# A change to a kernel

A Trainium2 kernel in raw Bass. Each change is traced through the code before it is run; then its result is given, and at the end why.

## The inputs

From the reference program:

~~~python
D_MODEL = 1024
BATCH = 1
SEQ = 1024
DEPTH = 1
M_WIDTH = D_MODEL
M_HEADS = 4
M_HEAD_DIM = M_WIDTH // M_HEADS
M_CHUNK = 128
CONV_WIDTH = 4
A_GROUPS = ((128, 1), (512, 4), (2048, 16))
N_GROUPS = 3
A_HEADS_PER_GROUP = 4
A_HEAD_DIM = 128
A_OUT_WIDTH = A_HEADS_PER_GROUP * A_HEAD_DIM
A_QKV_WIDTH = N_GROUPS * A_OUT_WIDTH
A_BLOCK = 128
ROPE_DIM = A_HEAD_DIM // 4
ROPE_THETA = 500000.0
NORM_EPS = 1e-6
NEG_INF = -1e30
IN_SPLITS = (M_WIDTH, M_WIDTH, M_WIDTH, M_WIDTH, M_WIDTH, 2 * M_HEADS, A_QKV_WIDTH, A_QKV_WIDTH, A_QKV_WIDTH, A_OUT_WIDTH, D_MODEL, D_MODEL)
IN_WIDTH = 5 * M_WIDTH + 2 * M_HEADS + 3 * A_QKV_WIDTH + A_OUT_WIDTH + 2 * D_MODEL
kernel_name = 'hybrid_mlstm_dilated_attn_block'
_drawn_inputs = setup_inputs
def setup_inputs(seed: int = 0) -> dict:
    key = jax.random.key(seed)
    ks = jax.random.split(key, 12)
    f32 = jnp.float32
    nrm = jax.random.normal
    x = nrm(ks[0], (BATCH, SEQ, D_MODEL), f32)
    pre_norm_w = 1.0 + 0.05 * nrm(ks[1], (DEPTH, D_MODEL), f32)
    w_in = nrm(ks[2], (DEPTH, D_MODEL, IN_WIDTH), f32) * D_MODEL ** -0.5
    b_if = jnp.concatenate([0.1 * nrm(ks[3], (DEPTH, M_HEADS), f32), jnp.linspace(3.0, 6.0, M_HEADS, dtype=f32)[None, :] + 0.1 * nrm(ks[4], (DEPTH, M_HEADS), f32)], axis=-1)
    conv_w = nrm(ks[5], (DEPTH, CONV_WIDTH, 2 * M_WIDTH), f32) * CONV_WIDTH ** -0.5
    conv_b = 0.01 * nrm(ks[6], (DEPTH, 2 * M_WIDTH), f32)
    m_norm_w = 1.0 + 0.05 * nrm(ks[7], (DEPTH, M_WIDTH), f32)
    w_proj_m = nrm(ks[8], (DEPTH, M_WIDTH, D_MODEL), f32) * M_WIDTH ** -0.5
    w_proj_a = nrm(ks[9], (DEPTH, A_OUT_WIDTH, D_MODEL), f32) * A_OUT_WIDTH ** -0.5
    w_out = nrm(ks[10], (DEPTH, D_MODEL, D_MODEL), f32) * D_MODEL ** -0.5
    post_norm_w = 1.0 + 0.05 * nrm(ks[11], (DEPTH, D_MODEL), f32)
    return {'x': x, 'pre_norm_w': pre_norm_w, 'w_in': w_in, 'b_if': b_if, 'conv_w': conv_w, 'conv_b': conv_b, 'm_norm_w': m_norm_w, 'w_proj_m': w_proj_m, 'w_proj_a': w_proj_a, 'w_out': w_out, 'post_norm_w': post_norm_w}
def setup_inputs(seed=0):
    import zlib
    import numpy as np
    out = dict(_drawn_inputs(seed))
    spreads = {}
    factors = {'conv_b': 8.0}
    for name, (base, spread) in spreads.items():
        noise = np.random.default_rng([zlib.crc32(name.encode()), seed]).standard_normal(out[name].shape)
        drawn = base * np.exp(spread * noise) if base else spread * noise
        out[name] = jnp.asarray(drawn.astype(out[name].dtype))
    for name, factor in factors.items():
        out[name] = (out[name] * factor).astype(out[name].dtype)
    return out
~~~

## The kernel

This version passes the check below. Parts that the changes do not touch are left out, as marked.

~~~python
from contextlib import ExitStack
import numpy as np
import concourse.bass as bass
from concourse import mybir
from concourse.alu_op_type import AluOpType as ALU
ACT = mybir.ActivationFunctionType
AX = mybir.AxisListType
F32 = mybir.dt.float32
F32R = mybir.dt.float32r
BF16 = mybir.dt.bfloat16
P = 128
DM = 1024
S = 1024
KT = DM // P
NT = S // P
MH, MD = 4, 256
# ... lines 17 to 19 left out
DIL = [d for _, d in GROUPS]
assert all(w // d == P for w, d in GROUPS)
EPS = 1e-6
# ... lines 23 to 29 left out
C_ZA = C_VA + NG * AOUT
C_GM = C_ZA + AOUT
# ... lines 32 to 37 stand in the diff
        self.head, self.part, self.tile, self.width = head, part, tile, width
def att_quanta(h):
    out = [Quantum(kind, "T", h, tile=g) for kind in ("va", "ka", "qa") for g in range(NG)]
    return out + [Quantum("za", "T", h)]
def mlstm_quanta(h):
    out = [Quantum("mconv", "T", h, part=p, tile=d) for p in range(2) for d in range(2)]
    out += [Quantum("mo", "N", h, part=i, width=256) for i in range(2)]
    out += [Quantum("mv", "N", h, part=i, width=256) for i in range(2)]
    return out + [Quantum("mz", "T", h, tile=d) for d in range(2)]
def plan():
    quanta, slots = [Quantum("if", "T")], [("start", 0, 0, [0])]
# ... lines 49 to 53 left out
    gates = [Quantum("gate", "T", tile=t, part=p) for p in range(2) for t in range(KT)]
    for name, count in (("att", AH), ("mlstm", MH)):
        for h in range(count):
# ... lines 57 to 62 left out
            for n, k in enumerate(SLOT_QUANTA):
                slots.append((name, h, n, ids[at:at + k]))
# ... lines 65 to 71 stand in the diff
    per_residue = S // DIL[g] // P
    return 2 if per_residue > 1 and n % per_residue else 1
def places(n):
    return (0, key_tiles(0, n), 4)
def hybrid_kernel(nc, x, w_in, w_pm, w_pa, w_out, b_gate, conv_wt, conv_bt, pre_wt, m_wt, post_w,
                  c_ident, c_mask, c_tril, c_rope, out):
    quanta, slots = plan()
# ... lines 79 to 81 left out
    FIRST_PM = index[("pm", 0, 0, 0)]
    FIRST_Y = index[("y", 0, 0, 0)]
    loads = []
    splits_for = {}
    need = {}
    for q in range(NQ):
# ... lines 88 to 93 left out
        mine.append(("w", q))
        splits_for[q] = range(len(loads), len(loads) + len(mine))
# ... lines 96 to 108 stand in the diff
        post_no[i] = sum(z.kind in BY_DVE for z in quanta[:i + 1])
    rope_no = {i: sum(z.kind in ("ka", "qa") for z in quanta[:i + 1]) for i in range(NQ)}
    conv_no = {i: sum(z.kind == "mconv" for z in quanta[:i + 1]) for i in range(NQ)}
# ... lines 112 to 120 stand in the diff
            number(bank_no, ("score", h, n, 0))
            number(bank_no, ("score", h, n, 1))
        for q in last_qs:
            if quanta[q].kind == "va":
# ... lines 125 to 131 stand in the diff
            number(bank_no, ("decay",))
        if kind == "att":
            number(bank_no, ("probT", h, n, 0))
# ... lines 135 to 151 left out
    with ctx:
        at0 = (nc.sbuf_base + 63) // 64 * 64
        A_H = at0
        A_W = A_H + 2 * KT * S * 4
        A_D = A_W + (2 + 2 * WSLOTS) * 4096
        VE = MD + 1
# ... lines 158 to 161 left out
        hhi = at("hhi", [P, KT, S], F32R, A_H)
        hlo = at("hlo", [P, KT, S], F32R, A_H + KT * S * 4)
# ... lines 164 to 177 left out
        x_sb = at("x_sb", [P, NT, DM], F32, A_D)
# ... lines 179 to 187 left out
        y_sb = at("y_sb", [P, NT, DM], F32, A_H)
        x2_sb = at("x2_sb", [P, NT, DM], F32, A_H + NT * DM * 4)
        pw_sb = at("pw_sb", [P, DM], F32, A_D + 2 * KT * 4096)
# ... lines 191 to 207 left out
        ident = small("ident", [P, P], F32)
# ... lines 209 to 214 left out
        prew = small("prew", [P, KT], F32)
# ... lines 216 to 219 left out
        halfneg = small("halfneg", [P, NT], F32)
        ssq = small("ssq", [P, 2 * NT], F32)
# ... lines 222 to 226 left out
        ysq = small("ysq", [P, NT, 4], F32)
        ysum = small("ysum", [P, NT], F32)
        yrs = small("yrs", [P, NT], F32)
        junk = tmp
# ... lines 231 to 241 left out
        pos[0] = end
        assert pos[0] <= nc.sbuf_usable_end, (pos[0], nc.sbuf_usable_end)
# ... lines 244 to 249 stand in the diff
        share_dram = nc.dram_tensor("share_spill", [AH, NG, S], F32).ap()
        def sem(name):
            return ctx.enter_context(nc.semaphore(name))
# ... lines 253 to 258 left out
        hm_out = sem("hm_out")
        ml_out = sem("ml_out")
# ... lines 261 to 269 stand in the diff
        hi_done = sem("hi_done")
        ht_hi = sem("ht_hi")
        evac = sem("evac")
        a_step = sem("a_step")
        x_sq = sem("x_sq")
# ... lines 275 to 284 left out
        sq_done = sem("sq_done")
# ... lines 286 to 288 left out
        x_ms = sem("x_ms")
        x_norm = sem("x_norm")
        bank_free = sem("bank_free")
        f_ready = sem("f_ready")
        rows_ready = sem("rows_ready")
        post = sem("post")
# ... lines 295 to 305 left out
        m_norm = sem("m_norm")
        sum_done = sem("sum_done")
# ... lines 308 to 313 stand in the diff
        m_rs = sem("m_rs")
        y_rs = sem("y_rs")
        block = ctx.enter_context(nc.Block())
        def tcol(t):
            return proj[:, t % 2, :]
        @block.sync
        def _(sp):
            for t in range(NT):
                if t == 1:
                    sp.dma_start(ident[:], c_ident).then_inc(start_in, 16)
# ... lines 324 to 331 left out
            def columns(q):
# ... lines 333 to 344 left out
                if z.kind == "gate":
                    return w_in, (C_GM, C_GA)[p] + t * P
                if z.kind == "pa":
# ... lines 348 to 354 stand in the diff
                    sp.dma_start(ml_dram[h].rearrange("g (n p) c -> p (g n) c", p=P),
                                 ml[:, h % 2].rearrange("p g n c -> p (g n) c")).then_inc(ml_out, 16)
                if at == 4:
                    sp.wait_ge(ml_out, 16 * (h + 1))
                    if h:
                        sp.wait_ge(att_done, h)
# ... lines 361 to 373 left out
            for r, (what, i) in enumerate(loads):
                if r == 0:
                    continue
                if what == "w":
                    for h in range(AH):
                        first = index[("va", h + 2, 0, 0)] if h < AH - 2 else index[("mconv", h - AH + 2, 0, 0)]
                        att_exchange(h, i - first)
                        if i == first + 10:
                            sp.wait_ge(att_done, h + 1)
                            sp.dma_start(att_dram[h * P:(h + 1) * P, :], za_sb[h % 2][:]
                                         ).then_inc(att_out, 16)
                    for h in range(MH):
                        mark = index[("mo", h + 2, 0, 0)] if h < MH - 2 else (
                            index[("gate", 0, 0, 4)] if h == MH - 2 else FIRST_PA - 2)
                        if i == mark:
# ... lines 389 to 398 stand in the diff
                    sp.dma_start(raw[:, slot, 0:k, :], src[:, c:c + P].rearrange("(k p) c -> p k c", p=P)
                                 ).then_inc(raw_in[slot], 16)
                else:
                    if what == "att":
                        sp.wait_ge(att_out, 16 * AH)
                        src = att_dram
                    else:
                        sp.wait_ge(hm_out, 16 * MH)
# ... lines 407 to 415 stand in the diff
            sp.wait_ge(y_out, 16 * NT)
        def raw_wait(eng, r):
            if r == 0:
                eng.wait_ge(if_ready, 1)
# ... lines 420 to 425 stand in the diff
            if what == "w":
                k = AH if quanta[i].kind == "pa" else KT
                return src[:, 0:k, :], whi[:, wslot(i), 0:k, :], wlo[:, wslot(i), 0:k, :]
            flat = src.rearrange("p k c -> p (k c)")
            return (flat, athi[:, i, :], atlo[:, i, :]) if what == "att" else (flat, hmhi[:, i, :], hmlo[:, i, :])
        def split_target_wait(eng, r):
            what, i = loads[r]
            if what == "w":
                if i >= WSLOTS:
                    eng.wait_ge(pe_quantum, chunk_done(i - WSLOTS))
            elif what == "att":
                eng.wait_ge(hm_out, 16 * MH)
            else:
                eng.wait_ge(pe_quantum, FIRST_PA)
        @block.gpsimd
        def _(g):
            nc.gpsimd.memset(raw[:, 0, :, :], 0.0).then_inc(g_ready, 1)
            nc.gpsimd.memset(halfneg[:], -0.5).then_inc(g_ready, 1)
# ... lines 444 to 456 stand in the diff
            for kind, h, n, qs in slots:
                if (kind == "mlstm" and h and n == 0) or (kind == "tail" and n == 0):
                    hp = h - 1 if kind == "mlstm" else MH - 1
# ... lines 460 to 471 stand in the diff
            def work(key):
                i = bank_no[key]
                assert i == fills[0]
                fills[0] += 1
                if i >= 3:
                    pe.wait_ge(bank_free, i - 2)
# ... lines 478 to 485 stand in the diff
                        pe.wait_ge(evac, evac_no[q - 2])
                ws = wslot(q)
                slot = tcol(q)
                if z.form == "T":
                    mhi, mlo, k = hhi, hlo, KT
                    if z.kind == "pa":
                        mhi, mlo, k = athi, atlo, AH
# ... lines 493 to 498 stand in the diff
                                               m[:, kt, half * 512:(half + 1) * 512],
                                               start=(kt == 0 and w is whi and m is mhi),
# ... lines 501 to 521 stand in the diff
                for g in range(NG):
                    if g != 1:
                        b = work(("score", h, n, g // 2))
                    m, place = key_tiles(g, n), places(n)[g] % 4
                    mm = pe.matmul(b[:, place * P:(place + m) * P], qa_sb[h % 2][:, g, n * P:(n + 1) * P],
                                   ka_sb[h % 2][:, g, (n + 1 - m) * P:(n + 1) * P], start=True, stop=True)
                    if g:
                        mm.then_inc(pe_bank, 1)
            def probabilities(h, n):
                pe.wait_ge(p_exp, NG * (NT * h + n + 1))
                count = places(n)[1] + key_tiles(1, n)
# ... lines 533 to 592 left out
            def chunk_end(h, j):
# ... lines 594 to 600 left out
                if j < NT - 1:
                    pe.wait_ge(kw_done, (NT - 1) * h + j + 1)
                    for d in range(2):
                        b = work(("C", h, j, d))
                        pe.matmul(b[:, 0:VE], kw[:, d * P:(d + 1) * P], v[:, j, :],
                                  start=True, stop=True).then_inc(pe_bank, 1)
            def head_output(h):
                pe.wait_ge(m_norm, h + 1)
                for d in range(2):
                    for j2 in range(2):
                        b = work(("hmT", h, d, j2))
                        for i in range(4):
                            mm = pe.transpose(b[:, i * P:(i + 1) * P],
# ... lines 614 to 629 stand in the diff
                    scores(h, n)
                    if n:
# ... lines 632 to 639 left out
                last_qs = qs
                if (kind == "mlstm" and h and n == 1) or (kind == "tail" and n == 1):
# ... lines 642 to 648 stand in the diff
                            b = work(("cols", a, j2))
                            for i in range(4):
                                j = 4 * j2 + i
                                mm = pe.transpose(b[:, i * P:(i + 1) * P], r[:, j * P:(j + 1) * P], ident[:])
                            mm.then_inc(pe_bank, 1)
                    pe.wait_ge(dec_exp, 1)
                    b = work(("decay",))
                    for hh in range(MH):
                        mm = pe.matmul(b[:, hh * NT:(hh + 1) * NT], spread(hh), srow[:, 5, :],
# ... lines 658 to 667 left out
        def _(act):
            steps = [0]
            def step(ins):
                ins.then_inc(a_step, 1)
                steps[0] += 1
                act.wait_ge(a_step, steps[0])
            def hi(r):
                src, h, _ = split_views(r)
                raw_wait(act, r)
                split_target_wait(act, r)
# ... lines 678 to 683 stand in the diff
                slot = tcol(q)
                s = z.head % 2
                if z.kind == "if":
                    ins = nc.scalar.activation(rows[0][:], slot, ACT.Copy)
                elif z.kind in ("va", "ka", "qa"):
                    if z.kind == "qa" and z.head >= 2:
                        act.wait_ge(att_done, z.head - 1)
                    dst = (qa_sb if z.kind == "qa" else ka_sb)[s][:, z.tile, :]
                    ins = nc.scalar.activation(dst.rearrange("p (r u) -> p r u", r=DIL[z.tile]),
# ... lines 693 to 707 left out
                elif z.kind == "mo":
                    ins = nc.scalar.activation(mo_sb[s][:, 4 * z.part:4 * z.part + 4, :],
                                               slot.rearrange("p (n c) -> p n c", c=MD), ACT.Tanh, scale=0.5)
                elif z.kind == "mz":
# ... lines 712 to 715 left out
                    ins = nc.scalar.activation(mz_sb[s][:, z.tile, :], slot, ACT.Tanh, scale=0.5)
                elif z.kind == "gate":
                    dst = (gm_sb, ga_sb)[z.part]
# ... lines 719 to 736 stand in the diff
                                     keep[:, 0:NG * P].rearrange("p (g q) -> p g q", q=P), ACT.Copy
                                     ).then_inc(out_done, 1)
            def late(q):
                z = quanta[q]
                if z.kind == "mconv":
                    n = conv_no[q]
                    act.wait_ge(post, post_no[q])
                    if n > 1:
                        act.wait_ge(silu_done, n - 1)
                    nc.scalar.activation(tmp[:], mqk[z.head % 2][:, z.part, z.tile, :], ACT.Tanh,
                                         scale=(1.0, 16.0)[z.part]).then_inc(tanh_done, 1)
                if z.kind == "pm":
                    act.wait_ge(sum_done, z.tile + 1)
                    nc.scalar.activation(mghi[:, z.tile, :], ga_sb[:, z.tile, :], ACT.Copy,
                                         scale=0.5).then_inc(mg_hi, 1)
            for t in range(NT):
                act.wait_ge(x_in[t], 16)
                if t:
                    act.wait_ge(x_sq, t)
# ... lines 756 to 770 stand in the diff
                    act.wait_ge(max_done, NT * h + n + 1)
                    for g in range(NG):
                        p = prob[:, n % 2, places(n)[g] * P:(places(n)[g] + key_tiles(g, n)) * P]
                        nc.scalar.activation(p, p, ACT.Exp, bias=ml[:, h % 2, g, n, 0:1], scale=ASCALE,
                                             accum_out=ml[:, h % 2, g, n, 1:2]).then_inc(p_exp, 1)
# ... lines 776 to 822 left out
                now, waiting = (qs, []) if kind in ("fill", "tail") else (qs[:-1], qs[-1:])
                for q in qs:
                    take(q)
                    if kind == "mlstm" and n and q == qs[-1]:
                        act.wait_ge(pe_keep, keep_no[("A", h, n)] + 1)
                        act.wait_ge(chunk_ready, NT * h + n)
                        nc.scalar.activation(inter[:], keep[:, 0:VE], ACT.Copy, scale=cols[:, 1, n, h:h + 1]
# ... lines 830 to 836 stand in the diff
                    act.wait_ge(sq_done, NT * h + n)
                    nc.scalar.activation(sq_junk[:], mo_sb[h % 2][:, n, :], ACT.Square,
                                         scale=rden[:, n:n + 1], accum_out=msq[:, n:n + 1]).then_inc(sq_done, 1)
        @block.vector
        def _(dve):
            steps = [0]
            def step(ins):
                ins.then_inc(v_step, 1)
                steps[0] += 1
                dve.wait_ge(v_step, steps[0])
            V = nc.vector
            TS, TT, STT = V.tensor_scalar, V.tensor_tensor, V.scalar_tensor_tensor
            def rope(q):
                z = quanta[q]
                t = (qa_sb if z.kind == "qa" else ka_sb)[z.head % 2][0:32, z.tile, :]
# ... lines 852 to 857 left out
                TT(t, t, tmp[0:32, :], ALU.add).then_inc(rope_done, 1)
                dve.wait_ge(rope_done, rope_no[q])
            def after(q):
# ... lines 861 to 866 stand in the diff
                    dve.wait_ge(pe_quantum, q + 1)
                if z.kind in ("ka", "qa"):
                    rope(q)
                elif z.kind == "za":
                    STT(za_sb[s][:], za_sb[s][:], 1.0, slot, ALU.add, ALU.mult).then_inc(post, 1)
                elif z.kind == "mz":
                    STT(mz_sb[s][:, z.tile, :], mz_sb[s][:, z.tile, :], 1.0, slot, ALU.add, ALU.mult
                        ).then_inc(post, 1)
                elif z.kind == "mv" and z.part == 1:
                    V.memset(mv_sb[s][:, :, MD:VE], 1.0).then_inc(ones_done, 1)
                elif z.kind == "mconv":
# ... lines 878 to 885 left out
                    STT(y, tmp[:], 1.0, y, ALU.add, ALU.mult).then_inc(silu_done, 1)
                elif z.kind == "pa":
                    g = ga_sb[:, z.tile, :]
                    STT(g, g, 1.0, slot, ALU.add, ALU.mult).then_inc(post, 1)
                elif z.kind == "pm":
                    g, a = gm_sb[:, z.tile, :], ga_sb[:, z.tile, :]
                    STT(g, g, 1.0, slot, ALU.add, ALU.mult).then_inc(post, 1)
                    dve.wait_ge(post, post_no[q])
                    TT(a, a, g, ALU.add).then_inc(sum_done, 1)
# ... lines 895 to 900 stand in the diff
                step(V.stream_shuffle(rows[1][:], rows[0][:], [0] * 32))
                step(V.stream_shuffle(rows[2][:], rows[0][:], [1] * 32))
                step(TS(rows[1][:], rows[1][:], bg[:, 0:1], None, ALU.add))
                TS(rows[2][:], rows[2][:], bg[:, 1:2], None, ALU.add).then_inc(f_ready, 1)
# ... lines 905 to 929 left out
            def gate_columns():
                for a in range(4):
                    for j2 in range(2):
                        i = bank_no[("cols", a, j2)]
                        dve.wait_ge(pe_bank, i + 1)
                        V.tensor_copy(cols[:, a, 4 * j2:4 * j2 + 4, :],
                                      bank[i % 3][:].rearrange("p (j h x) -> p j h x", j=4, x=32)[:, :, :, 0]
                                      ).then_inc(bank_free, 1)
                i = bank_no[("decay",)]
                dve.wait_ge(pe_bank, i + 1)
                V.tensor_copy(decay[:].rearrange("p h j -> p (h j)"), bank[i % 3][:, 0:MH * NT]
                              ).then_inc(bank_free, 1)
# ... lines 942 to 975 left out
            def combine_groups(h):
                dve.wait_ge(share_in, 16 * (h + 1))
                dve.wait_ge(out_done, NT * (h + 1))
                dve.wait_ge(post, post_no[index[("za", h, 0, 0)]])
# ... lines 980 to 985 left out
                step(TT(share_sb[:, 0, :], share_sb[:, 0, :], share_sb[:, 2, :], ALU.add))
                STT(z, share_sb[:, 0, :], 0.5, z, ALU.mult, ALU.mult).then_inc(att_done, 1)
            dve.wait_ge(start_in, 16 * NSTART)
# ... lines 989 to 1008 stand in the diff
                step(TS(cw[:, tiles, :], cw[:, tiles, :], f, None, ALU.mult))
                step(TS(cb[:, tiles], cb[:, tiles], f, None, ALU.mult))
            TS(mw[:], mw[:], 0.5, None, ALU.mult).then_inc(cw_ready, 1)
            last_qs = []
            waiting = []
            for kind, h, n, qs in slots:
# ... lines 1015 to 1021 stand in the diff
                if kind == "att":
                    if h >= 2 and n == 0:
                        dve.wait_ge(ml_out, 16 * (h - 1))
                    for g in range(NG):
                        no = bank_no[("score", h, n, g // 2)]
                        dve.wait_ge(pe_bank, no + 1)
                        m, place = key_tiles(g, n), places(n)[g]
                        mask = mask_sb[:, 2 * P:3 * P] if g == 2 else mask_sb[:, (2 - m) * P:2 * P]
                        ins = V.tensor_tensor_reduce(
                            out=prob[:, n % 2, place * P:(place + m) * P],
                            in0=bank[no % 3][:, place % 4 * P:(place % 4 + m) * P], in1=mask,
                            scale=1.0, scalar=-3.0e38, op0=ALU.add, op1=ALU.max, accum_out=pmax[:, g:g + 1])
                        if g:
                            ins.then_inc(bank_free, 1)
                    dve.wait_ge(bank_free, no + 1)
                    TS(ml[:, h % 2, :, n, 0], pmax[:, 0:NG], -ASCALE, None, ALU.mult).then_inc(max_done, 1)
                hp = h - 1 if kind == "att" else AH - 1
                for q in last_qs:
                    z = quanta[q]
                    if z.kind == "va":
                        for j2 in range(2):
                            no = bank_no[("vT", q, j2)]
                            dve.wait_ge(pe_bank, no + 1)
                            V.tensor_copy(va_sb[z.head % 2][:, z.tile, j2 * 512:(j2 + 1) * 512], bank[no % 3][:]
                                          ).then_inc(bank_free, 1)
                last_qs = qs
                if hp >= 0 and (kind == "att" or (kind == "mlstm" and h == 0)):
                    if n == 1:
                        compare_groups(hp)
                    if n == 2:
                        group_shares(hp)
                    if n == 4:
                        combine_groups(hp)
                if kind == "mlstm":
                    c = NT * h + n
                    no = bank_no[("qk", h, n)]
                    dve.wait_ge(pe_bank, no + 1)
                    TT(dmat[:], bank[no % 3][:, P:2 * P], tril[:], ALU.add).then_inc(d_done, 1)
                    dve.wait_ge(e_done, c + 1)
                    TT(wmat[:], bank[no % 3][:, 0:P], emat[:], ALU.mult).then_inc(bank_free, 1)
                for q in waiting:
                    after(q)
                if (kind == "mlstm" and h and n == 0) or (kind == "tail" and n == 0):
                    head_norm(h - 1 if kind == "mlstm" else MH - 1)
# ... lines 1066 to 1071 stand in the diff
                    for b, (first, w) in enumerate(((0, places(n)[1] + key_tiles(1, n)), (4, 1))):
                        no = bank_no[("probT", h, n, b)]
                        dve.wait_ge(pe_bank, no + 1)
                        V.tensor_copy(probT[:, n % 2, first * P:(first + w) * P], bank[no % 3][:, 0:w * P]
                                      ).then_inc(bank_free, 1)
                if kind == "mlstm":
                    no = bank_no[("B", h, n)]
                    dve.wait_ge(pe_bank, no + 1)
# ... lines 1080 to 1092 left out
                    STT(o, o, 1.0, total[:, 0:MD], ALU.add, ALU.mult).then_inc(chunk_ready, 1)
                    dve.wait_ge(chunk_ready, NT * h + n + 1)
                    if n < NT - 1:
                        for d in range(2):
                            no = bank_no[("C", h, n, d)]
                            dve.wait_ge(pe_bank, no + 1)
                            if n:
                                STT(state[:, d, :], state[:, d, :], decay[:, h, n:n + 1], bank[no % 3][:, 0:VE],
# ... lines 1101 to 1116 stand in the diff
    residue = S // DIL[2]
    seen = np.concatenate([key >= query, key <= query,
# ... lines 1119 to 1126 left out
    return np.eye(P, dtype=np.float32), (mask.view(np.uint32) >> 16).astype(np.uint16), tril, rope
# ... lines 1128 to 1155 left out
~~~

## The check

Each version is built for the chip and then run in the instruction-level simulator with its race detector on. The run must end, and the outputs must be finite and agree with the reference within bounds. A version can fail by a data race, a semaphore race, a deadlock, NaN or inf, wrong values, a read of memory that it has not written, or a refusal by the build. The simulator fills memory that was never written with NaN and refuses most reads of bytes that still belong to an earlier tile.

## Change 1, to the kernel above

~~~diff
--- before.py
+++ after.py
@@ -32,6 +32,7 @@
 C_GA = C_GM + DM
 SLOT_QUANTA = (1, 1, 1, 2, 1, 1, 1, 2)
 WSLOTS = 4
+Y_ORDER = ((0, 0), (0, 1), (1, 0), (1, 1), (2, 0), (3, 0), (2, 1), (3, 1))
 class Quantum:
     def __init__(self, kind, form, head=0, part=0, tile=0, width=128):
         self.kind, self.form = kind, form
@@ -65,7 +66,7 @@
                 at += k
     tail = take(gates[10:] + [Quantum("pa", "T", tile=t) for t in range(KT)]
                 + [Quantum("pm", "T", tile=t) for t in range(KT)]
-                + [Quantum("y", "N", tile=c, part=i, width=256) for c in range(4) for i in range(2)])
+                + [Quantum("y", "N", tile=c, part=i, width=256) for c, i in Y_ORDER])
     slots += [("tail", 0, i, [q]) for i, q in enumerate(tail)]
     return quanta, slots
 def key_tiles(g, n):
@@ -96,13 +97,21 @@
         loads += mine
     for q in range(NQ):
         last = q + 1 if quanta[q].width == 256 and quanta[q].part == 0 else q
+        if quanta[q].kind == "y":
+            last = FIRST_Y + 2 * quanta[q].tile + 1
         need[q] = splits_for[last][-1] + 1
+    pool_lo = [sum(what == "w" for what, _ in loads[:r]) for r in range(len(loads) + 1)]
+    dve_lo = [r - n for r, n in enumerate(pool_lo)]
+    def split_after(q):
+        if q == FIRST_Y + 3:
+            return [*splits_for[q + 3], *splits_for[q + 4]]
+        return splits_for[q + 3] if q < FIRST_Y + 3 else ()
     def wslot(q):
         return (q - 1) % WSLOTS
     def chunk_done(q):
         return 1 if q == 0 else 2 * ((q - 1) // 2) + 3
-    BY_ACT = {"if", "va", "ka", "qa", "za", "mconv", "mv", "mo", "mz", "gate", "y"}
-    BY_DVE = {"za", "mconv", "mz", "pa", "pm"}
+    BY_ACT = {"if", "va", "ka", "qa", "za", "mconv", "mv", "mo", "mz", "gate"}
+    BY_DVE = {"za", "mconv", "mz", "pa", "pm", "y"}
     evac_no, post_no = {}, {}
     for i, q in enumerate(quanta):
         evac_no[i] = sum(z.kind in BY_ACT for z in quanta[:i + 1])
@@ -112,9 +121,12 @@
     bank_no, keep_no = {}, {}
     def number(table, key):
         table[key] = len(table)
-    for n2 in range(2):
-        for kt in range(KT):
-            number(bank_no, ("ht", kt, n2))
+    ht_order = [(kt, 0) for kt in range(3)]
+    for kt in range(KT):
+        ht_order += [(kt, 1)] + ([(kt + 3, 0)] if kt + 3 < KT else [])
+    ht_free = {k: i for i, k in enumerate(ht_order)}
+    for i in range(2 * KT):
+        number(bank_no, ("ht", i))
     last_qs = []
     for kind, h, n, qs in slots:
         if kind == "att":
@@ -125,7 +137,7 @@
                 number(bank_no, ("vT", q, 0))
                 number(bank_no, ("vT", q, 1))
         last_qs = qs
-        if kind == "fill" and n == 4:
+        if kind == "fill" and n == 3:
             for a in range(4):
                 for j2 in range(2):
                     number(bank_no, ("cols", a, j2))
@@ -244,6 +256,7 @@
         proj = ctx.enter_context(nc.psum_tensor("proj", [P, 2, 1024], F32))
         bank = [ctx.enter_context(nc.psum_tensor(f"bank{i}", [P, 512], F32)) for i in range(3)]
         keep = ctx.enter_context(nc.psum_tensor("keep", [P, 512], F32))
+        ht_bank = [proj[:, i // 2, i % 2 * 512:(i % 2 + 1) * 512] for i in range(4)] + [b[:] for b in bank] + [keep[:]]
         att_dram = nc.dram_tensor("att_spill", [AOUT, S], F32).ap()
         hm_dram = nc.dram_tensor("hm_spill", [DM, S], F32).ap()
         ml_dram = nc.dram_tensor("ml_spill", [AH, NG, S, 2], F32).ap()
@@ -261,9 +274,11 @@
         ml_in = sem("ml_in")
         share_out = sem("share_out")
         share_in = sem("share_in")
+        pw_in = sem("pw_in")
         x2_in = sem("x2_in")
         y_out = sem("y_out")
         pe_quantum = sem("pe_quantum")
+        pe_ytile = sem("pe_ytile")
         pe_bank = sem("pe_bank")
         pe_keep = sem("pe_keep")
         pe_pv = sem("pe_pv")
@@ -308,6 +323,7 @@
         mg_lo = sem("mg_lo")
         y_ms = sem("y_ms")
         y_done = sem("y_done")
+        out_lo = sem("out_lo")
         lo_done = sem("lo_done")
         g_ready = sem("g_ready")
         x_rs = sem("x_rs")
@@ -348,7 +364,7 @@
                     return w_pa, t * P
                 if z.kind == "pm":
                     return w_pm, t * P
-                return w_out, z.tile * 256 + z.part * P
+                return w_out, (q - FIRST_Y) * P
             def att_exchange(h, at):
                 if at == 3:
                     sp.wait_ge(p_exp, NG * NT * (h + 1))
@@ -389,10 +405,19 @@
                             sp.wait_ge(bank_free, bank_no[("hmT", h, 1, 1)] + 1)
                             sp.dma_start(hm_dram[h * MD:(h + 1) * MD, :].rearrange("(d p) s -> p d s", p=P),
                                          mz_sb[h % 2][:]).then_inc(hm_out, 16)
+                if what == "w" and i == FIRST_PM + 4:
+                    sp.wait_ge(pe_quantum, FIRST_PM)
+                    sp.dma_start(pw_sb[:], post_w.partition_broadcast(P)).then_inc(pw_in, 16)
+                if what == "w" and i == FIRST_Y + 5:
+                    sp.wait_ge(pe_quantum, FIRST_Y)
+                    sp.dma_start(x2_sb[:], x.rearrange("(t p) d -> p t d", p=P)).then_inc(x2_in, 16)
                 slot = r % 2
                 if r >= 2:
                     sp.wait_ge(hi_done, r - 1)
-                    sp.wait_ge(lo_done, r - 1)
+                    if loads[r - 2][0] == "w":
+                        sp.wait_ge(lo_done, pool_lo[r - 1])
+                    else:
+                        sp.wait_ge(out_lo, dve_lo[r - 1])
                 if what == "w":
                     src, c = columns(i)
                     k = src.shape[0] // P
@@ -407,9 +432,6 @@
                         src = hm_dram
                     sp.dma_start(raw[:, slot, :, :].rearrange("p k c -> p (k c)"), src[i * P:(i + 1) * P, :]
                                  ).then_inc(raw_in[slot], 16)
-            sp.wait_ge(pe_quantum, FIRST_Y)
-            sp.dma_start(x2_sb[:], x.rearrange("(t p) d -> p t d", p=P)).then_inc(x2_in, 16)
-            sp.dma_start(pw_sb[:], post_w.partition_broadcast(P)).then_inc(x2_in, 16)
             for t in range(NT):
                 sp.wait_ge(y_done, t + 1)
                 sp.dma_start(out[t * P:(t + 1) * P, :], y_sb[:, t, :]).then_inc(y_out, 16)
@@ -420,6 +442,11 @@
             else:
                 slot = r % 2
                 eng.wait_ge(raw_in[slot], 16 * (r // 2 + (1 if slot else 0)))
+        def y_tile_wait(eng, q, i):
+            if i < 3:
+                eng.wait_ge(pe_ytile, 3 * (q - FIRST_Y) + i + 1)
+            else:
+                eng.wait_ge(pe_quantum, q + 1)
         def split_views(r):
             what, i = loads[r]
             src = raw[:, r % 2, :, :]
@@ -444,13 +471,14 @@
             def lo(r):
                 src, hi, low = split_views(r)
                 raw_wait(g, r)
-                g.wait_ge(hi_done, r + 1)
-                nc.gpsimd.tensor_tensor(low, src, hi.bitcast(F32), ALU.subtract).then_inc(lo_done, 1)
+                if loads[r][0] == "w":
+                    g.wait_ge(hi_done, r + 1)
+                    nc.gpsimd.tensor_tensor(low, src, hi.bitcast(F32), ALU.subtract).then_inc(lo_done, 1)
             g.wait_ge(g_ready, 2)
-            for i in range(2):
-                g.wait_ge(x_ms, i + 1)
-                nc.gpsimd.tensor_tensor(ssq[:, NT + 4 * i:NT + 4 * i + 4], ssq[:, 4 * i:4 * i + 4],
-                                        halfneg[:, 0:4], ALU.pow).then_inc(x_rs, 1)
+            for t in range(NT):
+                g.wait_ge(x_ms, t + 1)
+                nc.gpsimd.tensor_tensor(ssq[:, NT + t:NT + t + 1], ssq[:, t:t + 1], halfneg[:, 0:1], ALU.pow
+                                        ).then_inc(x_rs, 1)
             for q in range(3):
                 for r in splits_for[q]:
                     lo(r)
@@ -460,12 +488,12 @@
                     g.wait_ge(m_ms, hp + 1)
                     nc.gpsimd.tensor_tensor(mrs[:], msq[:], halfneg[:], ALU.pow).then_inc(m_rs, 1)
                 for q in qs:
-                    for r in splits_for.get(q + 3, ()):
+                    for r in split_after(q):
                         lo(r)
-            for i in range(2):
-                g.wait_ge(y_ms, i + 1)
-                nc.gpsimd.tensor_tensor(yrs[:, 4 * i:4 * i + 4], ysum[:, 4 * i:4 * i + 4],
-                                        halfneg[:, 0:4], ALU.pow).then_inc(y_rs, 1)
+            for t in range(NT):
+                g.wait_ge(y_ms, t + 1)
+                nc.gpsimd.tensor_tensor(yrs[:, t:t + 1], ysum[:, t:t + 1], halfneg[:, 0:1], ALU.pow
+                                        ).then_inc(y_rs, 1)
         @block.tensor
         def _(pe):
             fills = [0]
@@ -478,8 +506,12 @@
                 return bank[i % 3]
             def quantum(q):
                 z = quanta[q]
-                pe.wait_ge(lo_done, need[q])
+                pe.wait_ge(lo_done, pool_lo[need[q]])
+                if dve_lo[need[q]]:
+                    pe.wait_ge(out_lo, dve_lo[need[q]])
                 if q >= 2:
+                    if quanta[q - 2].kind == "y":
+                        pe.wait_ge(sq_done, MH * NT + 4 * (q - 1 - FIRST_Y))
                     if quanta[q - 2].kind in BY_DVE:
                         pe.wait_ge(post, post_no[q - 2])
                     else:
@@ -493,6 +525,8 @@
                     if z.kind == "pm":
                         mhi, mlo = hmhi, hmlo
                     for kt in range(k):
+                        if q == 0:
+                            pe.wait_ge(bank_free, max(ht_free[kt, 1], ht_free[1, 1]) + 1)
                         for w, m in ((whi, mhi), (whi, mlo), (wlo, mhi)):
                             for half in range(2):
                                 mm = pe.matmul(slot[:, half * 512:(half + 1) * 512], w[:, ws, kt, :],
@@ -501,21 +535,23 @@
                                                stop=(kt == k - 1 and w is wlo))
                 else:
                     shi, slo = (mghi, mglo) if z.kind == "y" else (hhi, hlo)
-                    if z.kind == "y":
-                        pe.wait_ge(mg_lo, KT)
                     count = 1024 // z.width
                     first = z.part * count if z.width == 256 else 0
                     if z.width == 256:
-                        ws = wslot(q - z.part)
+                        ws = wslot(FIRST_Y + 2 * z.tile if z.kind == "y" else q - z.part)
                     for i in range(count):
                         t = first + i
                         for kt in range(KT):
+                            if q == FIRST_Y and i == 0:
+                                pe.wait_ge(mg_lo, kt + 1)
                             for s, w in ((shi, whi), (shi, wlo), (slo, whi)):
                                 rhs = w[:, ws:ws + 2, kt, :] if z.width == 256 else w[:, ws, kt, :]
                                 mm = pe.matmul(slot[:, i * z.width:(i + 1) * z.width],
                                                s[:, kt, t * P:(t + 1) * P], rhs,
                                                start=(kt == 0 and s is shi and w is whi),
                                                stop=(kt == KT - 1 and s is slo))
+                        if z.kind == "y" and i < count - 1:
+                            mm.then_inc(pe_ytile, 1)
                 mm.then_inc(pe_quantum, 1)
             def scores(h, n):
                 pe.wait_ge(rope_done, rope_no[index[("qa", h, 0, NG - 1)]])
@@ -614,16 +650,20 @@
                                               mo_sb[h % 2][:, 4 * j2 + i, d * P:(d + 1) * P], ident[:])
                         mm.then_inc(pe_bank, 1)
             pe.wait_ge(start_in, 16 * NSTART)
-            for n2 in range(2):
+            for t in range(4):
+                pe.wait_ge(x_norm, t + 1)
+                for kt in range(KT):
+                    mm = pe.transpose(ht_bank[kt][:, t * P:(t + 1) * P], x_sb[:, t, kt * P:(kt + 1) * P], ident[:])
+                    if t == 3:
+                        mm.then_inc(pe_bank, 1)
+            pe.wait_ge(x_norm, NT)
+            for kt in range(KT):
+                pe.wait_ge(bank_free, ht_free[kt, 0] + 1)
                 for i in range(4):
-                    pe.wait_ge(x_norm, 4 * n2 + i + 1)
-                for kt in range(KT):
-                    b = work(("ht", kt, n2))
-                    for i in range(4):
-                        mm = pe.transpose(b[:, i * P:(i + 1) * P],
-                                          x_sb[:, 4 * n2 + i, kt * P:(kt + 1) * P], ident[:])
-                    mm.then_inc(pe_bank, 1)
-            pe.wait_ge(bank_free, 2 * KT)
+                    mm = pe.transpose(ht_bank[kt][:, i * P:(i + 1) * P],
+                                      x_sb[:, 4 + i, kt * P:(kt + 1) * P], ident[:])
+                mm.then_inc(pe_bank, 1)
+            fills[0] = 2 * KT
             last_qs = []
             for kind, h, n, qs in slots:
                 if kind == "att":
@@ -642,7 +682,7 @@
                     head_output(h - 1 if kind == "mlstm" else MH - 1)
                 if kind == "mlstm":
                     chunk_start(h, n)
-                if kind == "fill" and n == 4:
+                if kind == "fill" and n == 3:
                     pe.wait_ge(rows_ready, 1)
                     for a, r in enumerate((rows[6], rows[0], rows[3], rows[2])):
                         for j2 in range(2):
@@ -678,6 +718,8 @@
                 nc.scalar.activation(h, src, ACT.Copy).then_inc(hi_done, 1)
             def take(q):
                 z = quanta[q]
+                if z.kind == "y":
+                    squares(q)
                 if z.kind not in BY_ACT:
                     return
                 act.wait_ge(pe_quantum, q + 1)
@@ -719,18 +761,14 @@
                     if z.part == 1 and z.tile == 0:
                         act.wait_ge(hm_out, 16 * (MH - 1))
                     ins = nc.scalar.activation(dst[:, z.tile, :], slot, ACT.Tanh, scale=0.5)
-                else:
-                    ins = nc.scalar.activation(y_sb[:, 4 * z.part:4 * z.part + 4, z.tile * 256:(z.tile + 1) * 256],
-                                               slot.rearrange("p (n c) -> p n c", c=256), ACT.Copy)
                 ins.then_inc(evac, 1)
-                if z.kind == "y":
-                    act.wait_ge(evac, evac_no[q])
-                    act.wait_ge(sq_done, MH * NT + 4 * (q - FIRST_Y))
-                    for i in range(4):
-                        t = 4 * z.part + i
-                        nc.scalar.activation(junk[:, 256 * i:256 * i + 256],
-                                             y_sb[:, t, z.tile * 256:(z.tile + 1) * 256], ACT.Square,
-                                             accum_out=ysq[:, t, z.tile:z.tile + 1]).then_inc(sq_done, 1)
+            def squares(q):
+                act.wait_ge(sq_done, MH * NT + 4 * (q - FIRST_Y))
+                for i in range(4):
+                    y_tile_wait(act, q, i)
+                    t, c = 4 * quanta[q].part + i, quanta[q].tile
+                    nc.scalar.activation(junk[:, 256 * i:256 * i + 256], tcol(q)[:, 256 * i:256 * i + 256],
+                                         ACT.Square, accum_out=ysq[:, t, c:c + 1]).then_inc(sq_done, 1)
             def output(h, n):
                 act.wait_ge(pe_pv, NT * h + n + 1)
                 nc.scalar.activation(qa_sb[h % 2][:, :, n * P:(n + 1) * P],
@@ -756,15 +794,14 @@
                 nc.scalar.activation(junk[:], x_sb[:, t, :], ACT.Square, accum_out=ssq[:, t:t + 1]
                                      ).then_inc(x_sq, 1)
             act.wait_ge(start_in, 16 * NSTART)
-            for n2 in range(2):
-                for kt in range(KT):
-                    i = bank_no[("ht", kt, n2)]
-                    act.wait_ge(pe_bank, i + 1)
-                    nc.scalar.activation(hhi[:, kt, n2 * 512:(n2 + 1) * 512], bank[i % 3][:], ACT.Copy,
-                                         scale=prew[:, kt:kt + 1]).then_inc(ht_hi, 1)
-                    if n2 == 1 and kt in (0, 3, 6):
-                        for r in splits_for[kt // 3]:
-                            hi(r)
+            hi(0)
+            for i, (kt, n2) in enumerate(ht_order):
+                act.wait_ge(pe_bank, n2 * KT + kt + 1)
+                nc.scalar.activation(hhi[:, kt, n2 * 512:(n2 + 1) * 512], ht_bank[kt], ACT.Copy,
+                                     scale=prew[:, kt:kt + 1]).then_inc(ht_hi, 1)
+                if i in (10, 15):
+                    for r in splits_for[i // 7]:
+                        hi(r)
             waiting = []
             for kind, h, n, qs in slots:
                 if kind == "att":
@@ -830,7 +867,7 @@
                                              ).then_inc(inter_done, 1)
                     if q in now:
                         late(q)
-                    for r in splits_for.get(q + 3, ()):
+                    for r in split_after(q):
                         hi(r)
                 if kind == "mlstm" and n == NT - 1:
                     act.wait_ge(chunk_ready, NT * (h + 1))
@@ -861,6 +898,9 @@
                 z = quanta[q]
                 slot = tcol(q)
                 s = z.head % 2
+                if z.kind == "y":
+                    result(q)
+                    return
                 if z.kind in BY_ACT:
                     dve.wait_ge(evac, evac_no[q])
                 else:
@@ -895,6 +935,35 @@
                     dve.wait_ge(mg_hi, z.tile + 1)
                     STT(mglo[:, z.tile, :], a, 0.5, mghi[:, z.tile, :].bitcast(F32), ALU.mult, ALU.subtract
                         ).then_inc(mg_lo, 1)
+            def lo(r):
+                src, h, low = split_views(r)
+                dve.wait_ge(hi_done, r + 1)
+                TT(low, src, h.bitcast(F32), ALU.subtract).then_inc(out_lo, 1)
+            def result(q):
+                z = quanta[q]
+                if q == FIRST_Y:
+                    dve.wait_ge(pw_in, 16)
+                def finish(t):
+                    dve.wait_ge(y_rs, t + 1)
+                    STT(y_sb[:, t, :], y_sb[:, t, :], yrs[:, t:t + 1], x2_sb[:, t, :], ALU.mult, ALU.add
+                        ).then_inc(y_done, 1)
+                if z.tile == 3:
+                    dve.wait_ge(post, post_no[q - 1])
+                    dve.wait_ge(x2_in, 16)
+                for i in range(4):
+                    t, c = 4 * z.part + i, slice(z.tile * 256, (z.tile + 1) * 256)
+                    y_tile_wait(dve, q, i)
+                    ins = TT(y_sb[:, t, c], tcol(q)[:, 256 * i:256 * i + 256], pw_sb[:, c], ALU.mult)
+                    if i == 3:
+                        ins.then_inc(post, 1)
+                    if z.tile == 3:
+                        dve.wait_ge(sq_done, MH * NT + 4 * (q - FIRST_Y) + i + 1)
+                        step(V.tensor_reduce(ysum[:, t:t + 1], ysq[:, t:t + 1, :], AX.X, ALU.add))
+                        TS(ysum[:, t:t + 1], ysum[:, t:t + 1], 1.0 / DM, EPS, ALU.mult, ALU.add).then_inc(y_ms, 1)
+                        if i:
+                            finish(t - 1)
+                if z.tile == 3:
+                    finish(t)
             def gate_rows():
                 dve.wait_ge(evac, 1)
                 dve.wait_ge(const_in, 16 * NCONST)
@@ -989,20 +1058,23 @@
             dve.wait_ge(g_ready, 2)
             step(V.tensor_copy(raw[:, 0, :, 0:P:32], ifw[:, :, 0:MH]))
             V.tensor_copy(raw[:, 0, :, 1:P:32], ifw[:, :, MH:2 * MH]).then_inc(if_ready, 1)
-            for n2 in range(2):
-                dve.wait_ge(x_sq, 4 * n2 + 4)
-                c = ssq[:, 4 * n2:4 * n2 + 4]
-                TS(c, c, 1.0 / DM, EPS, ALU.mult, ALU.add).then_inc(x_ms, 1)
-                dve.wait_ge(x_rs, n2 + 1)
-                for t in range(4 * n2, 4 * n2 + 4):
-                    TS(x_sb[:, t, :], x_sb[:, t, :], ssq[:, NT + t:NT + t + 1], None, ALU.mult).then_inc(x_norm, 1)
-            for n2 in range(2):
-                for kt in range(KT):
-                    i = bank_no[("ht", kt, n2)]
-                    dve.wait_ge(ht_hi, i + 1)
-                    part = slice(n2 * 512, (n2 + 1) * 512)
-                    STT(hlo[:, kt, part], bank[i % 3][:], prew[:, kt:kt + 1], hhi[:, kt, part].bitcast(F32),
-                        ALU.mult, ALU.subtract).then_inc(bank_free, 1)
+            def hidden_lo(i):
+                kt, n2 = ht_order[i]
+                dve.wait_ge(ht_hi, i + 1)
+                part = slice(n2 * 512, (n2 + 1) * 512)
+                STT(hlo[:, kt, part], ht_bank[kt], prew[:, kt:kt + 1], hhi[:, kt, part].bitcast(F32),
+                    ALU.mult, ALU.subtract).then_inc(bank_free, 1)
+            def mean_square(t):
+                dve.wait_ge(x_sq, t + 1)
+                TS(ssq[:, t:t + 1], ssq[:, t:t + 1], 1.0 / DM, EPS, ALU.mult, ALU.add).then_inc(x_ms, 1)
+            mean_square(0)
+            for t in range(NT):
+                if t + 1 < NT:
+                    mean_square(t + 1)
+                dve.wait_ge(x_rs, t + 1)
+                TS(x_sb[:, t, :], x_sb[:, t, :], ssq[:, NT + t:NT + t + 1], None, ALU.mult).then_inc(x_norm, 1)
+            for i in range(2 * KT):
+                hidden_lo(i)
             dve.wait_ge(const_in, 16 * NCONST)
             for part, f in ((0, 0.5), (1, 1.0 / 32.0)):
                 tiles = slice(part * KT, (part + 1) * KT)
@@ -1015,7 +1087,7 @@
                 if kind == "start":
                     gate_rows()
                     continue
-                if kind == "fill" and n == 4:
+                if kind == "fill" and n == 3:
                     gate_columns()
                 if (kind == "mlstm" and h and n == 1) or (kind == "tail" and n == 1):
                     head_gate(h - 1 if kind == "mlstm" else MH - 1)
@@ -1066,6 +1138,10 @@
                 now, waiting = (qs, []) if kind in ("fill", "tail") else (qs[:-1], qs[-1:])
                 for q in now:
                     after(q)
+                    if kind == "tail":
+                        for r in split_after(q):
+                            if loads[r][0] != "w":
+                                lo(r)
                 if kind == "att":
                     if NT * h + n >= 2:
                         dve.wait_ge(pe_pv, NT * h + n - 1)
@@ -1101,16 +1177,6 @@
                                     ALU.mult, ALU.add).then_inc(bank_free, 1)
                             else:
                                 V.tensor_copy(state[:, d, :], bank[no % 3][:, 0:VE]).then_inc(bank_free, 1)
-            dve.wait_ge(x2_in, 32)
-            for i in range(2):
-                dve.wait_ge(sq_done, MH * NT + 4 * (7 + i))
-                step(V.tensor_reduce(ysum[:, 4 * i:4 * i + 4], ysq[:, 4 * i:4 * i + 4, :], AX.X, ALU.add))
-                TS(ysum[:, 4 * i:4 * i + 4], ysum[:, 4 * i:4 * i + 4], 1.0 / DM, EPS, ALU.mult, ALU.add
-                   ).then_inc(y_ms, 1)
-                dve.wait_ge(y_rs, i + 1)
-                for t in range(4 * i, 4 * i + 4):
-                    step(STT(y_sb[:, t, :], y_sb[:, t, :], yrs[:, t:t + 1], pw_sb[:], ALU.mult, ALU.mult))
-                    TT(y_sb[:, t, :], y_sb[:, t, :], x2_sb[:, t, :], ALU.add).then_inc(y_done, 1)
 def constants():
     i = np.arange(P)
     query, key = i[:, None], i[None, :]
~~~

### Trace

1. Hunks in order.
- Plan: `Y_ORDER` reorders the eight y quanta.
- Tables: `need` for y, `pool_lo`/`dve_lo`, `split_after`; y moves from `BY_ACT` to `BY_DVE`.
- `ht` numbering becomes 16 plain indices with `ht_order`/`ht_free`; the `cols`/`decay` numbering moves from fill n==4 to n==3.
- PSUM: `ht_bank` spans all eight banks (4 in proj, 3 in bank, keep).
- Semaphores `pw_in`, `pe_ytile`, `out_lo` are new.
- SP: w_out columns go by `q - FIRST_Y`; `pw_sb` and `x2_sb` load earlier; raw reuse waits are split by load kind.
- Pool: `lo` only for "w" loads; `pow` per t.
- PE: new y waits, `pe_ytile` per 256-column piece, start transposes over eight banks, cols at n==3.
- ACT: the y evacuation is replaced by `squares` straight from PSUM.
- DVE: `lo`, `result`, `hidden_lo`, `mean_square` are added; the final normalisation block is removed.

2. Start phase. `ht_order` = (0,0),(1,0),(2,0),(0,1),(3,0),(1,1),(4,0),…,(4,1),(7,0),(5,1),(6,1),(7,1), which is 16 entries. The first PE pass writes bank kt for t=0..3 and increments `pe_bank` 8 times. The second pass for kt waits `bank_free >= ht_free[kt,0]+1`: 1, 2, 3, 5, 7 and so on. ACT trip 3 is (0,1): it needs `pe_bank` 9, and so only `bank_free` 1. Trip 4 is (3,0): it needs `pe_bank` 4. The last trip is (7,1): 16. No cycle appears. DVE reads a bank after `ht_hi`, so ACT and DVE do not meet in one bank.

3. Does quantum 0 write proj banks 0 and 1 too early? It waits `max(ht_free[kt,1], ht_free[1,1])+1`, which covers both banks' second halves and also hhi/hlo of kt. At kt=7 it has waited for 16, so quantum 1 and the first `work` (index 16) find every bank free. That closes the start.

4. Splits. `lo` on DVE runs only in the tail. An att load's split target waits for `hm_out` 16*MH, whose last DMA SP issues at `FIRST_PA - 2`, so att splits belong to tail slots. DVE waits `hi_done, r+1` after `after(q)`; ACT does `take`, `late`, then `hi`; the order agrees. For raw reuse, `pool_lo[r-1]` or `dve_lo[r-1]` counts load r-2. Good.

5. Weight slots for y. Let FY = FIRST_Y. Load FY+4 waits `chunk_done(FY)` = FY+2 (FY is odd, as the pairing requires), so both tile-0 quanta are done. FY+6 waits FY+4. Tiles 2 and 3 then hold distinct slots through positions 4..7. `split_after(FY+3)` supplies FY+6 and FY+7, which quantum FY+5 needs. No deadlock.

6. Loads moved earlier. `pw_sb` waits `pe_quantum` FIRST_PM; what else lies at A_D + 64 KiB is left out. `x2_sb` keeps its wait on FIRST_Y. DVE waits `pw_in` and `x2_in` before reading either.

7. y arithmetic. DVE writes `y*pw`, ACT sums squares of raw y, and `finish` computes `y_sb*yrs + x2`. For tile 3, `post_no[q-1]` covers the earlier columns, and `sq_done ≥ MH*NT + 4*(q-FY)+i+1` covers `ysq`. `finish(t-1)` follows a `step` issued after that column's TT. The sums and order hold.

8. y pieces in PSUM. `slot = tcol(q)` is 1024 fp32, two banks. Piece i has 256 columns, so i=0 and i=1 share one 2 KiB bank, and i=2 and i=3 the other. PE does `mm.then_inc(pe_ytile, 1)` after i=0 and goes straight on to i=1 in that same bank, columns 256..511, with no wait. At `pe_ytile >= 3*(q-FY)+1`, ACT runs Square on columns 0..255 and DVE runs `TT(y_sb..., tcol(q)[:, 0:256], ...)`. Does any line hold PE's i=1 until these reads end? PE's waits on `sq_done` and `post` stand only at the next use of the same proj half (`q - 2`). Nothing orders them. The Trainium skill's PSUM page says a TensorE write against a ScalarE or VectorE access in one bank and quadrant collides even at disjoint columns.

9. The two readers also meet. `y_tile_wait(act, q, i)` and `y_tile_wait(dve, q, i)` use the same count, with no semaphore between Square and TT. The same page counts reads by two engines in one bank and quadrant as collisions. For i=3 both wait `pe_quantum, q+1`, so they overlap there as well. The removed version had only ACT reading proj for y, after the whole quantum.

10. Fill n==3. Numbering puts `vT` of `last_qs` before `cols`. DVE runs `gate_columns()` at the top of the slot, before its loop over `last_qs`. If fill holds one quantum per slot in `att_quanta` order (lines 49 to 53 left out), then `last_qs` at n=3 is va g=2, where at n==4 it was a ka. Then vT takes indices 20 and 21, and cols 22..29. PE's cols 23 waits `bank_free >= 21`, met by DVE's copy of cols 22 rather than by the copy of vT 20; 23 % 3 = 2 = 20 % 3. vT 20 would be overwritten before being copied, giving wrong finite values in `va_sb`. This rests on the unseen fill layout, so it is a second, possible fault.

11. Remaining items. The [P,1] `pow` operands on GpSimd are in SBUF. Square and TT each take one PSUM input, legal for their engines. `pe_ytile` counts 3 per quantum, in agreement with `y_tile_wait`.

12. Weighing. The unordered same-bank accesses of steps 8 and 9 are on printed lines and recur in all eight y quanta. The step 10 overwrite depends on hidden lines and would show as wrong values only at the end. The forecast is a PSUM bank conflict between PE's next y piece and the ACT/DVE reads of the previous one. What remains for a pass is that disjoint columns are tolerated and that the fill layout is harmless.

Verdict before the run: it fails with a data race (chance of passing: 27 in 100).

### Result

The version failed with a data race.

~~~text
PsumBankConflict: PSUM bank conflict (core 0): DVE READ(proj) and the earlier PE WRITE(proj) both use PSUM bank 2, partitions 0-31, and nothing orders them: the earlier instruction is PE instruction #6975 and engine DVE is only synchronized with PE instructions through #6956.
Prior Instruction I-8989 :  PE Matmult out=[dt.float32@proj_set+1280:[[2048, 128], [1, 256]]] in=[dt.float32r@whi_52_set+768:[[4096, 128], [1024, 2], [1, 128]], dt.float32r@mghi_83_set+6272:[[8192, 128], [1, 128]]] start_tensor_calc=False stop_tensor_calc=False tile_size=(128, 128) tile_position=(0, 0) 
Current Instruction I-13052 : DVE TensorTensor wait:S[pe_ytile]>=1 out=[dt.float32@y_sb_89_set:[[8192, 128], [1, 256]]] in=[dt.float32@proj_set+1024:[[2048, 128], [1, 256]], dt.float32@pw_sb_91_set:[[1024, 128], [1, 256]]] op=AluOpType.mult 
~~~

## Trying a fix

Step 8 found it: PE #6975 writes columns from proj_set+1280 while DVE, past `pe_ytile` >= 1, reads from +1024, bank 2. Here the patch makes the handoffs whole banks; step 9's readers need ordering too. Step 10's early `gate_columns()` is likely wrong, so it moves.

~~~diff
--- before.py
+++ after.py
@@ -444,6 +444,6 @@
                 eng.wait_ge(raw_in[slot], 16 * (r // 2 + (1 if slot else 0)))
         def y_tile_wait(eng, q, i):
-            if i < 3:
-                eng.wait_ge(pe_ytile, 3 * (q - FIRST_Y) + i + 1)
+            if i < 2:
+                eng.wait_ge(pe_ytile, q - FIRST_Y + 1)
             else:
                 eng.wait_ge(pe_quantum, q + 1)
@@ -551,5 +551,5 @@
                                                start=(kt == 0 and s is shi and w is whi),
                                                stop=(kt == KT - 1 and s is slo))
-                        if z.kind == "y" and i < count - 1:
+                        if z.kind == "y" and i == 1:
                             mm.then_inc(pe_ytile, 1)
                 mm.then_inc(pe_quantum, 1)
@@ -953,5 +953,5 @@
                 for i in range(4):
                     t, c = 4 * z.part + i, slice(z.tile * 256, (z.tile + 1) * 256)
-                    y_tile_wait(dve, q, i)
+                    dve.wait_ge(sq_done, MH * NT + 4 * (q - FIRST_Y) + 2 * (i // 2) + 2)
                     ins = TT(y_sb[:, t, c], tcol(q)[:, 256 * i:256 * i + 256], pw_sb[:, c], ALU.mult)
                     if i == 3:
@@ -1088,6 +1088,4 @@
                     gate_rows()
                     continue
-                if kind == "fill" and n == 3:
-                    gate_columns()
                 if (kind == "mlstm" and h and n == 1) or (kind == "tail" and n == 1):
                     head_gate(h - 1 if kind == "mlstm" else MH - 1)
@@ -1118,4 +1116,6 @@
                                           ).then_inc(bank_free, 1)
                 last_qs = qs
+                if kind == "fill" and n == 3:
+                    gate_columns()
                 if hp >= 0 and (kind == "att" or (kind == "mlstm" and h == 0)):
                     if n == 1:
~~~

PE signals a bank after its second piece, ACT squares both pieces, and DVE then reads that bank while ACT may use the other. The new DVE wait depends on ACT's `squares(q)`, which needs no later DVE work, so no cycle appears. `gate_columns()` now follows the `vT` copies, in the order of `bank_no`. What remains is a hidden overlap, such as `pw_sb` loaded over live bytes, or another fault in the late normalisation. A pass is likely. Chance of passing: 83 in 100.

The patched version passed the check.

The pass confirms the handoff by whole banks and ACT before DVE in each bank; it was not run on a chip. The patch cures the fault and gives up the readers' overlap with the next piece in the same bank. In `result`, the tile-3 wait for `4 * (q - FIRST_Y) + i + 1` is now redundant. Moving `gate_columns()` rests on the left-out fill layout for its need, and no run tested it alone.

## Why change 1 failed

The rule is the Trainium skill's, on its PSUM page: guard by bank and quadrant, not by address. It measures a TensorE write against a VectorE read, disjoint columns included, as an error with mostly wrong reads, so an overlap in time is a fault on the chip too. Before the change, ACT alone read `proj` for y, after `pe_quantum`, and PE waited for `evac` before reusing that half.

The trace in hindsight. Step 8 decided it, and the result settles the doubt left in step 12: disjoint columns do not excuse the access.

Step 9's meeting of ACT and DVE is a fault by the same rule, but no run reported it; the patched version orders it by `sq_done`.

Step 10 rests on the left-out fill layout. Its numbers hold: cols 23 waits for `bank_free` 21, and 23 % 3 = 20 % 3 = 2. Its failure was not run. In the patched version `gate_columns()` follows the `last_qs` copies, which is the order of `bank_no` under any layout. In the first kernel, under the layout that step 10 assumes, n == 4 found a ka in `last_qs`, so no vT was pending.

Steps 4 and 6 also lean on left-out lines (the load list, the layout past `A_D`).

To carry over. When a PSUM result is handed to readers in pieces, check that no other engine, writer or second reader, can touch the same bank and quadrant while a read of it runs. Handing over whole banks is one way to meet this, not the only one.
